# A change to a kernel

A Trainium2 kernel in raw Bass. Each change is traced through the code before it is run; then its result is given, and at the end why.

## The inputs

From the reference program:

~~~python
D_MODEL = 1024
BATCH = 1
SEQ = 512
DEPTH = 2
N_MIXERS = 2
HEAD_DIM_A = 64
DIL_GROUPS = ((128, 1), (512, 4), (2048, 16))
HEADS_PER_GROUP_A = 6
N_HEADS_A = HEADS_PER_GROUP_A * len(DIL_GROUPS)
WIDTH_A = N_HEADS_A * HEAD_DIM_A
N_BUCKETS = 32
T5_MAX_DISTANCE = 1024
N_HEADS_B = 16
QK_NOPE_DIM = 64
QK_ROPE_DIM = 32
V_HEAD_DIM = 64
Q_LORA_RANK = 256
KV_LORA_RANK = 128
WIDTH_B = N_HEADS_B * V_HEAD_DIM
IN_B = Q_LORA_RANK + KV_LORA_RANK + QK_ROPE_DIM + WIDTH_B
ROPE_THETA = 10000.0
Q_BLOCK = 128
DEPTH_A = (DEPTH + N_MIXERS - 1) // N_MIXERS
DEPTH_B = DEPTH // N_MIXERS
DEEPNORM_ALPHA = (2.0 * DEPTH) ** 0.25
DEEPNORM_BETA = (8.0 * DEPTH) ** -0.25
LN_EPS = 1e-5
RMS_EPS = 1e-6
NEG_INF = -1e30
DEPTH_2 = 4
N_MIXERS_2 = 3
N_CONV_LAYERS = (DEPTH_2 + 2) // 3
N_POOL_LAYERS = (DEPTH_2 + 1) // 3
N_ATTN_LAYERS = DEPTH_2 // 3
CONV_WIDTH = 3
POOL_WINDOWS = (2, 4, 8, 16)
N_POOL_GROUPS = len(POOL_WINDOWS)
POOL_GROUP_CH = D_MODEL // N_POOL_GROUPS
def setup_inputs(seed=0):
    out = dict(first_inputs(seed))
    for name, value in second_inputs(seed + 1).items():
        if name != "x":
            out[name + "_2"] = value
    return out
def setup_inputs(seed=0):
    import zlib
    import numpy as np
    out = dict(_drawn_inputs(seed))
    spreads = {}
    factors = {'rel_bias': 8.0,
     'ada_b': 8.0,
     'a_w_in': 3.252,
     'a_w_out': 3.664,
     'b_q_norm': 8.0,
     'b_w_uq': 6.154,
     'b_kv_norm': 8.0,
     'lambda_k1_2': 8.0}
    for name, (base, spread) in spreads.items():
        noise = np.random.default_rng([zlib.crc32(name.encode()), seed]).standard_normal(out[name].shape)
        drawn = base * np.exp(spread * noise) if base else spread * noise
        out[name] = __import__('jax').numpy.asarray(drawn.astype(out[name].dtype))
    for name, factor in factors.items():
        out[name] = (out[name] * factor).astype(out[name].dtype)
    return out
~~~

## The kernel

This version passes the check below. Parts that the changes do not touch are left out, as marked.

~~~python
import math
from contextlib import ExitStack
import numpy as np
import concourse.bass as bass
from concourse import mybir
from concourse.alu_op_type import AluOpType as ALU
ACT = mybir.ActivationFunctionType
AX = mybir.AxisListType
F32 = mybir.dt.float32
F32R = mybir.dt.float32r
P = 128
S = 512
D = 1024
KD = D // P
QB = S // P
GROUPS = ((128, 1), (512, 4), (2048, 16))
NG = len(GROUPS)
HPG = 6
HA = HPG * NG
DA = 64
# ... lines 21 to 30 left out
DC = 128
# ... lines 32 to 44 left out
RING = 4
# ... lines 46 to 51 left out
A_CH = 13
# ... lines 53 to 71 left out
BASE = {}
_n = 0
for _name, _k in STAGES:
    BASE[_name] = _n
# ... lines 76 to 78 left out
COLS = {}
# ... lines 80 to 84 left out
N_COLS = _n
# ... lines 86 to 109 left out
def norm_col(layer, which, t):
    return COLS["norm_g"] + (layer * 4 + which) * KD + t
class Chain:
    def __init__(self, eng, sem):
        self.eng, self.sem, self.base, self.n = eng, sem, 0, 0
# ... lines 115 to 118 left out
    def later(self, ins):
        self.n += 1
        ins.then_inc(self.sem, 1)
# ... lines 122 to 136 left out
def build(nc, stream, ada_w, xT, cols, table, onehot, rope, inv_count, windows, ada_late, out):
# ... lines 138 to 145 left out
    u_hi = sb("u_hi", [P, KD, S], F32R)
    u_lo_at = place["at"]
    u_lo = sb("u_lo", [P, KD, S], F32R)
# ... lines 149 to 155 left out
    par = sb("par", [P, N_COLS])
    mod = sb("mod", [P, 48])
    sc = sb("sc", [P, KD])
    ident = sb("ident", [P, P])
# ... lines 160 to 171 left out
    tmp = sb("tmp", [P, 4, S])
    def region(start=0):
        at = {"n": arena + start}
# ... lines 175 to 241 left out
    ps = nc.alloc_psum_tensor("ps", [P, 8, S], F32)
# ... lines 243 to 246 left out
    def sem(name):
        return nc.alloc_semaphore(name)
    landed = [sem(f"chunk_landed{i}") for i in range(RING)]
    hi_ready = sem("chunk_hi_ready")
    lo_ready = sem("chunk_lo_ready")
# ... lines 252 to 276 left out
    u_hi_ready = sem("u_hi_ready")
    u_ready = sem("u_ready")
# ... lines 279 to 281 left out
    x_done = sem("x_done")
    sq_ready = sem("sq_ready")
    sq_used = sem("sq_used")
    y_last_sq = sem("last_output_squared")
# ... lines 286 to 291 stand in the diff
    ln_sq_used = sem("norm_squares_added")
    ln_sum = sem("norm_rest_summed")
    ln_d = sem("norm_rest_mean")
    ln_sq_summed = sem("norm_squares_summed")
# ... lines 296 to 349 left out
    c_half_out = sem("last_head_half_ready")
    c_bank_read = sem("head_projection_read")
    c_v_half = sem("head_values_half_done")
# ... lines 353 to 358 stand in the diff
        sp.dma_start(w_raw[:, slot, :], stream[c]).then_inc(landed[slot], 16)
    def split_hi(act, c0, step=0):
        slot = c0 % RING
        act.wait_ge(landed[slot], 16 * (c0 // RING + 1) + step * (16 // RING))
        if c0 >= RING:
            act.wait_ge(chunk_used, c0 - RING + 1 + step)
        nc.scalar.activation(w_hi[:, slot, :], w_raw[:, slot, :], ACT.Copy).then_inc(hi_ready, 1)
    def chunk_tiles(slot, t):
        return w_hi[:, slot, t * P:(t + 1) * P], w_lo[:, slot, t * P:(t + 1) * P]
    def product(o, w, v, start, stop):
        nc.tensor.matmul(o, w[0], v[0], start=start, stop=False)
        nc.tensor.matmul(o, w[0], v[1], start=False, stop=False)
        return nc.tensor.matmul(o, w[1], v[0], start=False, stop=stop)
    def u_parts(k):
        return u_hi[:, k, :], u_lo[:, k, :]
    def m_parts(k):
        return m_hi[:, k, :], m_lo[:, k, :]
    def group(pe, o, c0, step, tiles, before=None, done=None, start=True, stop=True):
        seen = None
        for n, (c, t, parts) in enumerate(tiles):
            if c != seen:
                if t == 0:
                    pe.wait_ge(lo_ready, c0 + c + 1 + step)
# ... lines 382 to 385 left out
            mm = product(o, chunk_tiles((c0 + c) % RING, t), parts, start and n == 0, stop and last)
            if last and done is not None:
# ... lines 388 to 390 left out
    def group_high_first(pe, o, c, parts):
        pe.wait_ge(hi_ready, c + 1)
        for k in range(KD):
            for j in range(2):
                nc.tensor.matmul(o, chunk_tiles(c % RING, k)[0], parts(k)[j], start=k == 0 and j == 0, stop=False)
        pe.wait_ge(lo_ready, c + 1)
        for k in range(KD):
            mm = nc.tensor.matmul(o, chunk_tiles(c % RING, k)[1], parts(k)[0], start=False, stop=k == KD - 1)
        mm.then_inc(chunk_used, 1)
    def x_square_tile(t):
        return sq[:, t % 2, :] if t % 4 < 2 else tmp[:, t % 2, :]
# ... lines 402 to 404 left out
    def block_sums(pe, b, src, first, last):
        for r in range(QB):
            mm = pe.matmul(bank(b, P, at=r * P), src[:, r * P:(r + 1) * P], ones[:, :],
                           start=first and r == 0, stop=last and r == QB - 1)
        return mm
    def summed(b):
        return bank(b).rearrange("p (r e) -> p r e", r=QB)[:, :, 0]
    def keep_busy(pe, b, count, width):
# ... lines 413 to 432 stand in the diff
    def dve_rs(dve, ch, n, dst):
        dve.wait_ge(dev_ready, n)
        ch(nc.vector.reciprocal(dst, dst))
    class Tally(dict):
        def up(self, name, k=1):
            self[name] = self.get(name, 0) + k
            return self[name]
    with nc.Block() as block:
        @block.sync
        def _(sp):
# ... lines 443 to 455 left out
            def load_bands(jp, hh):
# ... lines 457 to 459 left out
                for b in range(QB):
                    r = slice(32 * b, 32 * b + 32)
# ... lines 462 to 474 left out
            def four(i):
                for s in range(RING):
                    if not is_first(i):
                        sp.wait_ge(lo_ready, i * RING + s - RING + 1)
# ... lines 479 to 501 left out
            for t in range(KD):
                sp.wait_ge(x_done, X_DONE_BEFORE_LAST + t + 1)
# ... lines 504 to 506 left out
        def _(pool):
            nc.gpsimd.memset(ident[:, :], 0.0).then_inc(consts_made, 1)
# ... lines 509 to 514 left out
            def four(i):
                for s in range(RING):
                    pool.wait_ge(hi_ready, i * RING + s + 1)
                    for half in (slice(0, CW // 2), slice(CW // 2, CW)):
                        ins = nc.gpsimd.tensor_tensor(w_lo[:, s, half], w_raw[:, s, half], w_hi[:, s, half].bitcast(F32),
                                                      ALU.subtract)
                    ins.then_inc(lo_ready, 1)
            rounds(pool, N_CHUNKS // RING, four)
        @block.tensor
        def _(pe):
# ... lines 525 to 527 left out
            def turn(o, src):
                return pe.transpose(o, src, ident[:, :])
# ... lines 530 to 536 left out
            def spread_column(b, c0):
                for r in range(QB):
                    mm = pe.matmul(bank(b, P, at=r * P), bass.AP(col, c0 + r, [[32, P], [0, P]]), ident[:, :],
# ... lines 540 to 544 left out
            def layernorm_sums(layer):
# ... lines 546 to 552 left out
                pe.wait_ge(ln_sq_ready, KD * (layer + 1))
                block_sums(pe, 6, sq[:, 1, :], False, True).then_inc(ln_sq_summed, 1)
                pe.wait_ge(ln_d, layer + 1)
                spread_column(4, 4)
# ... lines 557 to 566 stand in the diff
                            pe.wait_ge(lo_ready, c0 + j + 1)
                        product(bank(j), chunk_tiles((c0 + j) % RING, k), u_parts(k), k == 0, False)
                for j in range(4):
                    for k in range(KD - late, KD):
                        if j == 0:
                            pe.wait_ge(u_ready, n["u"] - KD + k + 1)
                        mm = product(bank(j), chunk_tiles((c0 + j) % RING, k), u_parts(k), False, k == KD - 1)
                    mm.then_inc(chunk_used, 1)
                    if j == 2 and squares:
                        pe_sums(pe, n.up("acc"), acc[:, :])
            n.up("u", KD)
            def turn_rows(t):
# ... lines 579 to 581 left out
                for c in range(2):
                    w, o = slice(c * P, (c + 1) * P), bank(7 - t % 2, 1, at=480 + c)
# ... lines 584 to 587 left out
            def first_tile(k):
                pe.wait_ge(u_ready, k + 1)
                for j in range(4):
                    if k == 0:
                        pe.wait_ge(lo_ready, BASE["a_in"] + j + 1)
                    mm = product(bank(j), chunk_tiles((BASE["a_in"] + j) % RING, k), u_parts(k),
# ... lines 594 to 635 left out
            def a_values(jp):
# ... lines 637 to 640 left out
                c0 = BASE["a_in"] + A_CH * jp + 2 * NG
                for k in range(KD):
                    c, at = c0 + k // 2, k % 2 * NG * P
                    if k % 2 == 0:
                        pe.wait_ge(lo_ready, c + 1)
# ... lines 646 to 669 left out
            def a_scores(i):
# ... lines 671 to 681 left out
                product(bank(4 + i % 2), q[0], (ka_hi[r, 0, :], ka_lo[r, 0, :]), True, True).then_inc(s_done, 1)
# ... lines 683 to 738 left out
            def a_out_tile(m, k):
                tile = KA * m + k
                c, at = BASE["a_out"] + tile // TPC, tile % TPC
                if at == 0 or k == 0:
                    pe.wait_ge(lo_ready, c + 1)
                return product(bank(m % 4), chunk_tiles(c % RING, at), (ma_hi[:, k, :], ma_lo[:, k, :]),
# ... lines 745 to 755 left out
            for m in range(2, KD):
# ... lines 757 to 760 left out
                    if (KA * m + k) % TPC == TPC - 1 and k < KA - 1:
                        mm.then_inc(chunk_used, 1)
                mm.then_inc(chunk_used if m == KD - 1 else grp_done, 1)
# ... lines 764 to 770 stand in the diff
                    pe.wait_ge(gate_ready, G0 + g - 1)
                group(pe, bank(5 + g % 2), BASE["b_gate"] + g, 0, [(0, k, u_parts(k)) for k in range(KD)])
                if g == 1:
                    pe_sums(pe, n.up("acc"), acc[:, :])
# ... lines 775 to 793 left out
            def b_scores(i):
# ... lines 795 to 804 left out
                product(bank(4 + i % 3), q, k, True, True).then_inc(s_done, 1)
# ... lines 806 to 825 left out
            pe.wait_ge(lo_ready, BASE["b_v"] + 1)
# ... lines 827 to 852 left out
            def out8(base, count0, tile_ready, order=tuple(range(KD)), after_third=None):
                for k in order:
                    tile_ready(k)
                    for m in range(2):
                        if k == order[0]:
                            pe.wait_ge(lo_ready, base + m + 1)
# ... lines 859 to 869 left out
            def ffn(layer):
                opening(BASE[f"up{layer}"], True)
# ... lines 872 to 878 left out
                def up(it):
                    for f in range(2):
                        pe.wait_ge(h_done, layer * KF + (2 if f == 0 and is_first(it) else 3 + f) + 2 * it)
                        column(4 + f, 2 - 2 * f, 4 * it)
                rounds(pe, (KF - 4) // 2, up)
                def down(it):
                    first = is_first(it)
                    for j in range(4):
                        if not first:
                            pe.wait_ge(out_evac, OUT_BEFORE_FFN[layer] + 4 * it + j - 3)
                        h_last = lambda k: pe.wait_ge(h_done, layer * KF + max(k + 1, KF - 2))
                        group(pe, bank(DOWN_BANKS[j]), BASE[f"down{layer}"] + 3 * j, it * 12,
# ... lines 891 to 899 stand in the diff
                        if not (first and c < 2):
                            pe.wait_ge(conv_read, which * KD + 4 * it + c - 1)
                        for j in range(3):
                            if first and 3 * c + j < 4:
                                continue
                            group(pe, bank(3 * (c % 2) + j), BASE[f"conv_in{which}"] + 3 * c + j, it * 12,
# ... lines 906 to 909 left out
                pe_factor(pe, n)
            conv(0)
            ffn(0)
            def pool_project(g, b):
                slot, w0 = (BASE["pool"] + g // 2) % RING, g % 2 * S
                at = slice(b * P, (b + 1) * P)
                for k in range(2):
                    w = slice(w0 + 2 * P * k, w0 + 2 * P * (k + 1))
                    mm = product(bank(POOL_Z_BANKS[4 * (g // 2) + b], 2 * P, at=2 * P * (g % 2)),
                                 (u_hi[:, 2 * g + k, at], u_lo[:, 2 * g + k, at]),
# ... lines 920 to 922 left out
            for k in range(KD):
                pe.wait_ge(u_ready, n["u"] - KD + k + 1)
                sum_x_columns(k, 7)
                g = k // 2
                if k % 2:
                    pe.wait_ge(lo_ready, BASE["pool"] + g // 2 + 1)
# ... lines 929 to 982 left out
            def c_values(hd, half):
                unit = 6 * hd + 4 + half
                pe.wait_ge(c_bank_read, unit - 1 if hd else 1 + half)
                c0 = BASE["c_in"] + 6 * hd + 4
                for b in (2 * half, 2 * half + 1):
                    at = slice(b * P, (b + 1) * P)
                    for k in range(KD):
                        c, t = c0 + k // 4, k % 4
                        if k % 4 == 0:
                            pe.wait_ge(lo_ready, c + 1)
# ... lines 993 to 1001 left out
            def c_scores(hd, b):
# ... lines 1003 to 1005 left out
                for j in range(2):
# ... lines 1007 to 1009 left out
                    product(bank(5 + j), q, k, True, True).then_inc(s_done, 1)
# ... lines 1011 to 1029 left out
            def c_out_heads(m, k0, k1):
                if k0 == 0:
                    pe.wait_ge(lo_ready, BASE["c_out"] + m + 1)
# ... lines 1033 to 1108 left out
        def _(act):
# ... lines 1110 to 1154 left out
            def copy_bias(half):
                lo, hi = 2 * S * half, min(A_BIAS, 2 * S * (half + 1))
                act.wait_ge(bias_done, half + 1)
                nc.scalar.activation(bias_sb[0:HA, lo:hi],
                                     ps[0:HA, 4:6, :].rearrange("p a b -> p (a b)")[:, 0:hi - lo],
                                     ACT.Copy).then_inc(bias_copied, 1)
            for t in range(KD):
# ... lines 1162 to 1170 left out
                if t >= 2:
                    act.wait_ge(u_ready, t - 1)
                for dst in (u_hi[:, t, :], tmp[:, t % 2, :]):
                    nc.scalar.activation(dst, x[:, t, :], ACT.Identity, scale=mod[:, 8 + t:9 + t],
                                         bias=mod[:, t:t + 1]).then_inc(u_hi_ready, 1)
# ... lines 1176 to 1180 left out
            nc.scalar.activation(bias_sb[0:HC, A_BIAS_AT:], ps[0:HC, 4:6, :].rearrange("p a b -> p (a b)"),
                                 ACT.Copy).then_inc(bias_copied, 1)
# ... lines 1183 to 1189 left out
            def a_parts(jp, g, which):
# ... lines 1191 to 1195 left out
                if which:
                    ins = nc.scalar.activation(ka_hi[:, g, :], bank(b), ACT.Copy)
                else:
                    ins = nc.scalar.activation(qa_hi[:, g, :], bank(b), ACT.Copy, scale=DA ** -0.5)
                ins.then_inc(a_hi_ready, 1)
# ... lines 1201 to 1207 left out
            def a_tanh(jp, g):
# ... lines 1209 to 1212 left out
                nc.scalar.activation(tmp[:, 3, :], bank(A_GATE_BANKS[g]), ACT.Tanh, scale=0.5).then_inc(gate_tanh, 1)
# ... lines 1214 to 1217 left out
            def a_turned(i):
# ... lines 1219 to 1221 left out
                nc.scalar.activation(pta[:, i % 2, :], ps[:, 0:2, :].rearrange("p a b -> p (a b)")[:, 0:A_COLS],
                                     ACT.Copy).then_inc(t_evac, 1)
            def a_output_hi(k):
                nc.scalar.activation(ma_hi[:, k, :], ya[:, k, :], ACT.Copy).then_inc(ma_hi_ready, 1)
            for jp in range(NJ):
# ... lines 1227 to 1234 left out
                for b in range(QB):
# ... lines 1236 to 1239 left out
                    nc.scalar.activation(va[:, b, :], bank(A_V_BANKS[b], NG * P), ACT.Copy).then_inc(v_ready, 1)
# ... lines 1241 to 1274 left out
            def layernorm_parts(layer, stage, next_ada, next_scaled):
# ... lines 1276 to 1278 left out
                begin(stage)
                act.wait_ge(ln_var, layer + 1)
                nc.scalar.activation(col[:, 12:12 + QB], col[:, 12:12 + QB], ACT.Sqrt,
                                     bias=eps_ln[:, 0:1]).then_inc(dev_ready, 1)
# ... lines 1283 to 1289 stand in the diff
                nc.scalar.activation(x_square_tile(t) if t else acc[:, :], x[:, t, :], ACT.Square).then_inc(sq_ready, 1)
                if t == KD - 1:
# ... lines 1292 to 1302 stand in the diff
                    else:
                        x_square(t)
                    if windows_at is not None and t >= windows_at:
                        g = t - windows_at
                        act.wait_ge(win_landed, 16)
                        nc.scalar.activation(win[:, g, :], win_raw[:, g, :], ACT.Copy).then_inc(win_ready, 1)
            layernorm_parts(0, "b_lat", True, None)
# ... lines 1310 to 1315 left out
            for j in range(5):
                chunk("b_lat", j)
            for g in range(NPAIR):
# ... lines 1319 to 1322 left out
                nc.scalar.activation(tmp[:, 3, :], bank(5 + g % 2), ACT.Tanh, scale=0.5).then_inc(gate_tanh, 1)
# ... lines 1324 to 1326 left out
            def b_keys(p):
                act.wait_ge(grp_done, GRP0 + 2 * p + 2)
                for hh in range(2):
                    r = slice(64 * hh, 64 * hh + 64)
                    nc.scalar.activation(kb_hi[r, p % 2, hh, :], ps[r, 7, :], ACT.Copy).then_inc(k_hi_ready, 1)
            def b_query_hi(p, hh):
                act.wait_ge(q_read, 2 * p + hh + 1)
                nc.scalar.activation(qb_hi[:, p % 2, hh, :], tmp[:, hh, :], ACT.Copy).then_inc(q_hi_ready, 1)
            def b_output_hi(p):
                act.wait_ge(o_evac, O0 + 2 * p + 2)
                nc.scalar.activation(m_hi[:, p, :], tmp[:, 2 + p % 2, :], ACT.Copy).then_inc(mb_hi_ready, 1)
# ... lines 1338 to 1347 left out
            for j in range(2 * QB):
# ... lines 1349 to 1353 left out
                nc.scalar.activation(vb[:, b, half * S:(half + 1) * S], bank(j % 4), ACT.Copy).then_inc(v_ready, 1)
            chunk("b_v", 0)
            b_exp(0)
            for i in range(NB_BLOCKS):
# ... lines 1358 to 1363 left out
                nc.scalar.activation(ptb[:, i % 3, :, :].rearrange("p k e -> p (k e)"), bank(i % 2),
                                     ACT.Copy).then_inc(t_evac, 1)
# ... lines 1366 to 1394 left out
            def finish(nxt, stage):
# ... lines 1396 to 1399 left out
                nc.scalar.activation(col[:, 12:12 + QB], summed(7), ACT.Sqrt, bias=eps_rms[:, 0:1],
                                     scale=1.0 / D).then_inc(dev_ready, 1)
# ... lines 1402 to 1406 left out
            def ffn(layer, nxt, stage=None):
                def up(it):
                    first = is_first(it)
                    for f in range(2):
                        if not first:
                            chunk(f"up{layer}", 2 * f, 4 * it)
                        elif f == 0:
                            for c in range(3):
                                chunk(f"up{layer}", c, 0)
                            dev_of_added(rs_x, eps_rms)
                            chunk(f"up{layer}", 3, 0)
                        act.wait_ge(g_scaled, layer * KF + 2 * it + f + 1)
                        nc.scalar.activation(tmp[:, f, :], tmp[:, f, :], ACT.Silu).then_inc(g_silu, 1)
                        if not first:
                            chunk(f"up{layer}", 2 * f + 1, 4 * it)
# ... lines 1422 to 1434 left out
            def conv(which, nxt, stage):
                def in_body(it):
                    first = is_first(it)
# ... lines 1438 to 1448 left out
            nc.scalar.activation(col[:, 24:24 + QB], summed(7), ACT.Sqrt, bias=eps_rms[:, 0:1],
                                 scale=1.0 / D).then_inc(dev_ready, 1)
            act.wait_ge(pool_rs, 1)
            for q in range(2 * QB):
# ... lines 1453 to 1456 left out
                nc.scalar.activation(m_hi[:, q, :], bank(POOL_Z_BANKS[q]), ACT.Copy,
                                     scale=col[:, 24 + q % QB:25 + q % QB]).then_inc(z_hi_ready, 1)
# ... lines 1459 to 1464 left out
            nc.scalar.activation(col[:, 12:12 + QB], summed(7), ACT.Sqrt, bias=eps_rms[:, 0:1],
                                 scale=1.0 / D).then_inc(dev_ready, 1)
# ... lines 1467 to 1485 left out
            def c_norm(hd):
# ... lines 1487 to 1490 left out
                nc.scalar.activation(col[:, 12:12 + QB], summed(7), ACT.Sqrt, bias=eps_rms[:, 0:1],
                                     scale=1.0 / (2 * DC)).then_inc(dev_ready, 1)
# ... lines 1493 to 1529 left out
        def _(dve):
# ... lines 1531 to 1540 left out
            def ada_rows(t):
# ... lines 1542 to 1547 left out
                for k in range(1, KD - ADA_PE):
                    ins = nc.vector.scalar_tensor_tensor(out=a, in0=ada_ring[:, slot, k, :], scalar=sc[:, k:k + 1], in1=a,
# ... lines 1550 to 1584 left out
            def late_rows(c):
# ... lines 1586 to 1588 left out
                if k == 0:
                    if r >= 2:
                        dve.wait_ge(late_turned, r - 1)
                    ins = nc.vector.tensor_scalar(a, late_ring[:, slot, :], sc[:, 0:1], None, ALU.mult)
                else:
                    ins = nc.vector.scalar_tensor_tensor(out=a, in0=late_ring[:, slot, :], scalar=sc[:, k:k + 1], in1=a,
# ... lines 1595 to 1655 left out
            def a_output_lo(k):
                dve.wait_ge(ma_hi_ready, k + 1)
                nc.vector.tensor_tensor(ma_lo[:, k, :], ya[:, k, :], ma_hi[:, k, :].bitcast(F32),
                                        ALU.subtract).then_inc(m_split, 1)
# ... lines 1660 to 1698 left out
            def less_first_mean(m):
                nc.vector.tensor_tensor(x[:, m, :], x[:, m, :], tmp[:, 0, :], ALU.subtract).then_inc(x_done, 1)
# ... lines 1701 to 1703 left out
            def add_norm_square(layer, m):
                dve.wait_ge(ln_sq_ready, KD * layer + m + 1)
                nc.vector.tensor_tensor(acc2[:, :], acc2[:, :], sq[:, m % 2, :], ALU.add).then_inc(ln_sq_used, 1)
                dve.wait_ge(ln_sq_used, (KD - 2) * layer + m)
            def residual(m, layer, b):
                g0 = 24 * layer + 16 + m
                nc.vector.scalar_tensor_tensor(out=x[:, m, :], in0=bank(b), scalar=mod[:, g0:g0 + 1], in1=x[:, m, :],
                                               op0=ALU.mult, op1=ALU.add).then_inc(out_evac, 1)
# ... lines 1712 to 1714 left out
                elif m == 1:
                    nc.vector.tensor_tensor(acc[:, :], x[:, 0, :], x[:, 1, :], ALU.add).then_inc(acc_ready, 1)
                    residual_scaled(2)
                elif m == 2:
# ... lines 1719 to 1722 left out
                    dve.wait_ge(x_done, n["xd"])
                    ch(nc.vector.tensor_tensor(acc[:, :], x[:, 0, :], x[:, 1, :], ALU.add))
                    ch(add_to_sum(2))
                elif m == 3:
                    residual_less_mean(4)
                    less_first_mean(3)
                    dve.wait_ge(x_done, n["xd"])
# ... lines 1730 to 1740 left out
            def layernorm(layer, nxt_scaled):
# ... lines 1742 to 1747 left out
                nc.vector.scalar_tensor_tensor(out=c, in0=summed(6), scalar=1.0 / D, in1=dd, op0=ALU.mult,
                                               op1=ALU.subtract).then_inc(ln_var, 1)
# ... lines 1750 to 1755 left out
                for t in range(KD):
                    g0, b0 = COLS["ln_g"] + 8 * layer + t, COLS["ln_b"] + 8 * layer + t
                    v = x[:, t, :] if nxt_scaled is None else tmp[:, 2 + t % 2, :]
                    ch(nc.vector.scalar_tensor_tensor(out=v, in0=x[:, t, :], scalar=par[:, g0:g0 + 1],
                                                      in1=bank(5), op0=ALU.mult, op1=ALU.mult))
                    if nxt_scaled is not None:
                        v = v.rearrange("p (r b a) -> p a b r", r=4, b=4)
                        next_parts(nxt_scaled, t)
                    ins = nc.vector.tensor_scalar(x[:, t, :], v, par[:, b0:b0 + 1], None, ALU.add)
                    ins.then_inc(x_done, 1)
                    n.up("xd")
                    if nxt_scaled is None and t:
# ... lines 1768 to 1770 left out
                if nxt_scaled is None:
                    first_lo(KD - 1)
                    n.up("u", KD)
                    dve.wait_ge(u_ready, n["u"])
                next_parts(nxt_scaled, KD)
            def add_square(dst, t, last):
                dve.wait_ge(sq_ready, n.up("sq"))
                nc.vector.tensor_tensor(dst[:, :], dst[:, :], sq[:, t % 2, :], ALU.add).then_inc(sq_used, 1)
# ... lines 1779 to 1790 stand in the diff
                dve.wait_ge(sq_ready, n.up("sq", 2 if t == 1 else 1))
                nc.vector.tensor_tensor(acc[:, :], acc[:, :], x_square_tile(t),
                                        ALU.add).then_inc(sq_used, 2 if t == 1 else 1)
# ... lines 1794 to 1805 stand in the diff
                    add_x_square(2)
                elif added and t == KD:
                    for k in range(3, KD):
                        add_x_square(k)
# ... lines 1810 to 1820 left out
            c0 = BASE["b_lat"]
            for j in range(3):
                dve.wait_ge(chunk_used, c0 + j + 1)
                ch(nc.vector.tensor_copy(lat[:, j, :], bank(j)))
            ch(nc.vector.tensor_tensor(tmp[:, 0, :], lat[:, 0, :], lat[:, 0, :], ALU.mult))
            ch(nc.vector.tensor_tensor(tmp[:, 1, :], lat[:, 1, :], lat[:, 1, :], ALU.mult))
            nc.vector.tensor_tensor(acc[:, :], tmp[:, 0, :], tmp[:, 1, :], ALU.add).then_inc(acc_ready, 1)
            nc.vector.tensor_tensor(sq[:, 0, :], lat[:, 2, :], lat[:, 2, :], ALU.mult).then_inc(acc_ready, 1)
            def b_gate(g):
                dve.wait_ge(gate_tanh, VE0 + g + 1)
                nc.vector.scalar_tensor_tensor(out=ggb[:, g, :], in0=tmp[:, 3, :], scalar=1.0, in1=bank(5 + g % 2),
                                               op0=ALU.add, op1=ALU.mult).then_inc(gate_ready, 1)
            def normed(hi, lo, src, g0, factor, at):
# ... lines 1834 to 1837 left out
            dve.wait_ge(chunk_used, c0 + 5)
# ... lines 1839 to 1865 left out
            def b_query_lo(p, hh):
                dve.wait_ge(q_hi_ready, 2 * p + hh + 1)
                nc.vector.tensor_tensor(qb_lo[:, p % 2, hh, :], tmp[:, hh, :], qb_hi[:, p % 2, hh, :].bitcast(F32),
                                        ALU.subtract).then_inc(q_evac, 1)
            def b_key_lo(p, hh):
                dve.wait_ge(k_hi_ready, 2 * p + hh + 1)
                r = slice(64 * hh, 64 * hh + 64)
                ins = nc.vector.tensor_tensor(kb_lo[r, p % 2, hh, :], ps[r, 7, :], kb_hi[r, p % 2, hh, :].bitcast(F32),
                                              ALU.subtract)
                ins.then_inc(k_evac, 1) if hh else ch(ins)
# ... lines 1876 to 1880 left out
            def b_output_lo(p):
                dve.wait_ge(mb_hi_ready, p + 1)
                nc.vector.tensor_tensor(m_lo[:, p, :], tmp[:, 2 + p % 2, :], m_hi[:, p, :].bitcast(F32),
                                        ALU.subtract).then_inc(m_split, 1)
# ... lines 1885 to 1930 left out
            residual_scaled(0)
            for m in range(KD):
                dve.wait_ge(chunk_used, BASE["b_out"] + m + 1)
# ... lines 1934 to 1957 stand in the diff
                n.up("out")
                if m < KD - 1:
                    nc.vector.tensor_copy(y[:, m, :], bank(b)).then_inc(out_evac, 1)
# ... lines 1961 to 1965 left out
            def ffn(layer, nxt):
                rs_of_x()
                def column(fi, at, f, step):
                    c1 = BASE[f"up{layer}"] + 2 * fi + 2 * step
                    dve.wait_ge(chunk_used, c1 + 1)
                    nc.vector.tensor_tensor(tmp[:, f, :], bank(at), rs_x[:, :], ALU.mult).then_inc(g_scaled, 1)
                    dve.wait_ge(chunk_used, c1 + 2)
                    ch(nc.vector.tensor_tensor(tmp[:, 2 + f, :], bank(at + 1), rs_x[:, :], ALU.mult))
                    dve.wait_ge(g_silu, layer * KF + fi + 1 + step)
                    ch(nc.vector.tensor_tensor(tmp[:, 2 + f, :], tmp[:, 2 + f, :], tmp[:, f, :], ALU.mult))
                    parts(h_hi[:, fi + step, :], h_lo[:, fi + step, :], tmp[:, 2 + f, :], h_done)
                for fi, at in enumerate((0, 2, 4, 0)):
                    column(fi, at, fi % 2, 0)
                def up(it):
                    for f in range(2):
                        column(4 + f, 2 - 2 * f, f, 2 * it)
# ... lines 1982 to 1991 left out
            def conv(which, layer, nxt):
                rs_of_x()
                def in_body(it):
                    for c in range(4):
                        ci = 4 * it + c
                        c1 = BASE[f"conv_in{which}"] + 3 * ci
                        for j in range(3):
                            dve.wait_ge(chunk_used, c1 + j + 1)
                            ins = nc.vector.tensor_tensor(cv[:, j, :], bank(3 * (c % 2) + j), rs_x[:, :], ALU.mult)
                            ins.then_inc(conv_read, 1) if j == 2 else ch(ins)
# ... lines 2002 to 2013 left out
                        nc.vector.tensor_tensor(m_lo[:, ci, :], cv[:, 2, :], m_hi[:, ci, :].bitcast(F32),
                                                ALU.subtract).then_inc(conv_done, 1)
# ... lines 2016 to 2026 left out
            for q in range(2 * QB):
                dve.wait_ge(z_hi_ready, q + 1)
                nc.vector.scalar_tensor_tensor(out=m_lo[:, q, :], in0=bank(POOL_Z_BANKS[q]),
                                               scalar=col[:, 24 + q % QB:25 + q % QB], in1=m_hi[:, q, :].bitcast(F32),
                                               op0=ALU.mult, op1=ALU.subtract).then_inc(pool_in, 1)
# ... lines 2032 to 2043 left out
            def c_queries(hd, j):
# ... lines 2045 to 2052 left out
                ins = nc.vector.tensor_tensor(qc_lo[:, hd % 2, j, :], tmp[:, j, :],
                                              qc_hi[:, hd % 2, j, :].bitcast(F32), ALU.subtract)
                ins.then_inc(q_evac, 1) if j else ch(ins)
            def c_keys(hd, j):
# ... lines 2057 to 2063 left out
                ins = nc.vector.tensor_tensor(kc_lo[:, hd % 2, j, :], tmp[:, 2 + j, :],
                                              kc_hi[:, hd % 2, j, :].bitcast(F32), ALU.subtract)
                ins.then_inc(k_evac, 1) if j else ch(ins)
            def c_values(hd, half):
# ... lines 2068 to 2072 left out
                for b in (2 * half, 2 * half + 1):
                    ins = nc.vector.tensor_scalar(vc[:, b, :], bank(unit % 2, 2 * P, at=2 * P * (b % 2)),
                                                  col[:, 24 + b:25 + b], None, ALU.mult)
                    ins.then_inc(c_bank_read, 1) if b % 2 else ch(ins)
                if half:
                    nc.vector.memset(col[:, 29:30], 0.0).then_inc(v_ready, 1)
            def c_maxima(hd, b):
                if b == 0:
                    dve.wait_ge(band_c_landed, 16 * (hd + 1))
                for j in range(2):
# ... lines 2083 to 2085 left out
                    nc.vector.tensor_tensor_reduce(pc[:, b % 2, j, :], bank(5 + j), band_c[:, hd % 2, o0:o0 + S], 1.0,
                                                   -3.0e38, ALU.add, ALU.max, col[:, j:j + 1]).then_inc(s_read, 1)
                dve.wait_ge(s_read, R1 + 8 * hd + 2 * b + 2)
                nc.vector.tensor_scalar(col[:, 2:4], col[:, 0:2], -1.0, None, ALU.mult).then_inc(m_ready, 1)
            def c_probs(hd, b):
# ... lines 2091 to 2094 left out
                nc.vector.scalar_tensor_tensor(out=pc[:, b % 2, 0, :], in0=pc[:, b % 2, 1, :],
                                               scalar=col[:, 10:11], in1=pc[:, b % 2, 0, :], op0=ALU.mult,
                                               op1=ALU.add).then_inc(p_ready, 1)
# ... lines 2098 to 2104 left out
            def c_outputs(hd):
                ch.sync()
                dve.wait_ge(c_spread, hd + 1)
                for e in range(2):
# ... lines 2109 to 2111 left out
                    ins = nc.vector.tensor_tensor(m_lo[:, k, :], tmp[:, e, :], m_hi[:, k, :].bitcast(F32),
# ... lines 2113 to 2199 left out
def _constants():
# ... lines 2201 to 2224 left out
    for g, w in enumerate(POOLS):
        for b in range(QB):
            first = max(0, P * b - 8)
# ... lines 2228 to 2234 left out
def kernel(**inputs):
# ... lines 2236 to 2304 left out
    late = np.concatenate([w[i, :, :, j].reshape(KD, P, D) for i, j in ((0, 2), (1, 0), (1, 1), (1, 2))])
# ... lines 2306 to 2326 left out
~~~

## The check

Each version is built for the chip and then run in the instruction-level simulator with its race detector on. The run must end, and the outputs must be finite and agree with the reference within bounds. A version can fail by a data race, a semaphore race, a deadlock, NaN or inf, wrong values, a read of memory that it has not written, or a refusal by the build. The simulator fills memory that was never written with NaN and refuses most reads of bytes that still belong to an earlier tile.

## Change 1, to the kernel above

~~~diff
--- before.py
+++ after.py
@@ -286,6 +286,9 @@
     y_sums = sem("output_square_columns")
     y_factor = sem("output_factor_columns")
     y_spread = sem("output_factor_spread")
+    x_half = sem("x_first_half_done")
+    u_hi_half = sem("u_hi_first_half_ready")
+    u_half = sem("u_first_half_ready")
     ln_first_sum = sem("norm_first_tiles_summed")
     ln_mean0 = sem("norm_provisional_mean")
     ln_sq_ready = sem("norm_squares_ready")
@@ -353,6 +356,9 @@
     rsx_turned = sem("rs_x_turned")
     rsx_col = sem("rs_x_column_ready")
     out_stored = sem("out_stored")
+    HALF = S // 2
+    HALVED = 3
+    halves = (slice(0, HALF), slice(HALF, S))
     def bank(b, n=S, p0=0, p1=P, at=0):
         return ps[p0:p1, b, at:at + n]
     def load_chunk(sp, c, slot):
@@ -413,20 +419,28 @@
         for _ in range(count):
             pe.matmul(bank(b, width), ones[:, :], bass.AP(ident, 0, [[P, P], [0, width // P], [1, P]]),
                       start=True, stop=True)
-    def pe_factor(pe, n):
+    def pe_factor(pe, n, halved=True):
         pe.wait_ge(acc_ready, n.up("acc"))
         block_sums(pe, 7, acc, True, False)
         pe.wait_ge(y_last_sq, n.up("last"))
         block_sums(pe, 7, sq[:, 1, :], False, True).then_inc(y_sums, 1)
-        pe_spread(pe, n)
-    def pe_spread(pe, n):
+        pe_spread(pe, n, halved)
+    def pe_spread(pe, n, halved=True):
         keep_busy(pe, 5, 2, 2 * P)
         pe.wait_ge(y_factor, n.up("fin"))
         for b in range(QB):
             r = bass.AP(col, 12 + b, [[32, P], [0, P]])
-            mm = pe.matmul(bank(6, P, at=b * P), r, ident[:, :], start=True, stop=True)
-        mm.then_inc(y_spread, 1)
-        keep_busy(pe, 5, 6, 2 * P)
+            if halved:
+                o = bank(4 + b // 2, P, at=(b + 2) % 4 * P)
+            else:
+                o = bank(6, P, at=b * P)
+            mm = pe.matmul(o, r, ident[:, :], start=True, stop=True)
+            if b == QB - 1 or (halved and b == 1):
+                mm.then_inc(y_spread, 1)
+        if halved:
+            keep_busy(pe, 6, 3, 2 * P)
+        else:
+            keep_busy(pe, 5, 6, 2 * P)
     def act_dev(act, n, dst, width, eps, b=7):
         act.wait_ge(sums_done, n)
         nc.scalar.activation(dst, bank(b), ACT.Sqrt, bias=eps[:, 0:1], scale=1.0 / width).then_inc(dev_ready, 1)
@@ -557,10 +571,22 @@
                 pe.wait_ge(ln_factor, layer + 1)
                 spread_column(5, 12)
                 keep_busy(pe, 3, 5, 2 * P)
-            def opening(c0, squares):
+            def opening(c0, squares, halved=True):
                 n.up("u", KD)
                 late = 2
-                for k in range(KD - late):
+                first = HALVED if halved else 0
+                for k in range(first):
+                    for h, w in enumerate(halves):
+                        if h:
+                            pe.wait_ge(u_ready, n["u"] - KD + k + 1)
+                        else:
+                            pe.wait_ge(u_half, n.up("uh"))
+                        for j in range(4):
+                            if k == 0 and h == 0:
+                                pe.wait_ge(lo_ready, c0 + j + 1)
+                            product(bank(j, HALF, at=HALF * h), chunk_tiles((c0 + j) % RING, k),
+                                    (u_hi[:, k, w], u_lo[:, k, w]), k == 0 and h == 0, False)
+                for k in range(first, KD - late):
                     pe.wait_ge(u_ready, n["u"] - KD + k + 1)
                     for j in range(4):
                         if k == 0:
@@ -764,7 +790,7 @@
                 if m == 2:
                     layernorm_first()
             layernorm_sums(0)
-            opening(BASE["b_lat"], False)
+            opening(BASE["b_lat"], False, False)
             group(pe, bank(4), BASE["b_lat"] + 4, 0, [(0, k, u_parts(k)) for k in range(KD)])
             for g in range(NPAIR):
                 if g >= 2:
@@ -891,9 +917,9 @@
                               [(k // TPC, k % TPC, (h_hi[:, k, :], h_lo[:, k, :])) for k in range(KF)],
                               before=h_last if first and j == 0 else None)
                 rounds(pe, 2, down)
-                pe_factor(pe, n)
+                pe_factor(pe, n, layer in (1, 2))
             def conv(which):
-                opening(BASE[f"conv_in{which}"], True)
+                opening(BASE[f"conv_in{which}"], True, which == 1)
                 def in_body(it):
                     first = is_first(it)
                     for c in range(4):
@@ -1283,7 +1309,7 @@
                 if next_ada:
                     ada_parts()
                 if next_scaled is not None:
-                    scaled_parts(*next_scaled)
+                    scaled_parts(*next_scaled, halved=False)
             def x_square_to_add(t):
                 if t >= 5:
                     act.wait_ge(sq_used, n.get("squ", 0) + t - 3)
@@ -1292,11 +1318,17 @@
                     n.up("squ", KD)
             def dev_of_added(dst, eps):
                 act_dev(act, n.up("sums"), dst[:, :], D, eps)
-            def scaled_parts(layer, which, windows_at=None):
+            def scaled_parts(layer, which, windows_at=None, halved=True):
                 for t in range(KD):
+                    g0 = norm_col(layer, which, t)
+                    rest = slice(0, S)
+                    if halved and windows_at is None and t < HALVED:
+                        first, rest = halves
+                        act.wait_ge(x_half, n.up("xh"))
+                        nc.scalar.activation(u_hi[:, t, first], x[:, t, first], ACT.Copy,
+                                             scale=par[:, g0:g0 + 1]).then_inc(u_hi_half, 1)
                     act.wait_ge(x_done, n.up("xd"))
-                    g0 = norm_col(layer, which, t)
-                    nc.scalar.activation(u_hi[:, t, :], x[:, t, :], ACT.Copy,
+                    nc.scalar.activation(u_hi[:, t, rest], x[:, t, rest], ACT.Copy,
                                          scale=par[:, g0:g0 + 1]).then_inc(u_hi_ready, 1)
                     if windows_at is None:
                         x_square_to_add(t)
@@ -1779,12 +1811,16 @@
                 dve.wait_ge(sq_used, n["sq"])
                 if last:
                     nc.vector.tensor_copy(col[:, 31:32], dst[:, 0:1]).then_inc(acc_ready, 1)
-            def scaled_tile(layer, which, t):
-                dve.wait_ge(u_hi_ready, n.up("u_hi"))
+            def scaled_tile(layer, which, t, w=slice(0, S)):
+                if w == halves[0]:
+                    dve.wait_ge(u_hi_half, n.up("u_hih"))
+                else:
+                    dve.wait_ge(u_hi_ready, n.up("u_hi"))
                 g0 = norm_col(layer, which, t)
-                nc.vector.scalar_tensor_tensor(out=u_lo[:, t, :], in0=x[:, t, :], scalar=par[:, g0:g0 + 1],
-                                               in1=u_hi[:, t, :].bitcast(F32), op0=ALU.mult,
-                                               op1=ALU.subtract).then_inc(u_ready, 1)
+                ins = nc.vector.scalar_tensor_tensor(out=u_lo[:, t, w], in0=x[:, t, w], scalar=par[:, g0:g0 + 1],
+                                                     in1=u_hi[:, t, w].bitcast(F32), op0=ALU.mult,
+                                                     op1=ALU.subtract)
+                ins.then_inc(u_half if w == halves[0] else u_ready, 1)
             def add_x_square(t):
                 if t > 1:
                     dve.wait_ge(sq_used, n["sq"])
@@ -1794,12 +1830,14 @@
                 if t == KD - 1:
                     dve.wait_ge(sq_used, n["sq"])
                     nc.vector.tensor_copy(col[:, 31:32], acc[:, 0:1]).then_inc(acc_ready, 1)
-            def next_parts(nxt, t):
+            def next_parts(nxt, t, w=slice(0, S)):
                 if nxt is None:
                     return
                 layer, which, added = nxt
                 if t >= 1:
-                    scaled_tile(layer, which, t - 1)
+                    scaled_tile(layer, which, t - 1, w)
+                if w == halves[0]:
+                    return
                 if added and t == 4:
                     add_x_square(1)
                 elif added and t == 6:
@@ -1934,24 +1972,31 @@
                 residual(m, 1, m % 4)
             layernorm(1, (0, 0, True))
             def finish(layer, which, nxt):
-                f = n.up("fin")
+                halved = nxt is not None and nxt[2]
                 c = col[:, 12:12 + QB]
                 dve.wait_ge(dev_ready, n.up("dev"))
                 nc.vector.reciprocal(c, c).then_inc(y_factor, 1)
-                dve.wait_ge(y_spread, f)
-                factor = bank(6)
-                def scaled_y(t):
+                whole = slice(0, S)
+                units = [(t, w) for t in range(KD) for w in (halves if halved and t < HALVED else (whole,))]
+                if halved:
+                    factor = ps[:, 4:6, :].rearrange("p a b -> p (a b)")[:, HALF:HALF + S]
+                else:
+                    factor = bank(6)
+                def scaled_y(t, w):
+                    if t == 0:
+                        dve.wait_ge(y_spread, n.up("spread"))
                     g0 = norm_col(layer, which, t)
-                    ch.later(nc.vector.scalar_tensor_tensor(out=tmp[:, 2 + t % 2, :], in0=y[:, t, :],
-                                                            scalar=par[:, g0:g0 + 1], in1=factor, op0=ALU.mult,
+                    ch.later(nc.vector.scalar_tensor_tensor(out=tmp[:, 2 + t % 2, w], in0=y[:, t, w],
+                                                            scalar=par[:, g0:g0 + 1], in1=factor[:, w], op0=ALU.mult,
                                                             op1=ALU.mult))
-                scaled_y(0)
-                for t in range(KD):
+                scaled_y(*units[0])
+                for i, (t, w) in enumerate(units):
                     ch.sync()
-                    nc.vector.tensor_tensor(x[:, t, :], x[:, t, :], tmp[:, 2 + t % 2, :], ALU.add).then_inc(x_done, 1)
-                    if t + 1 < KD:
-                        scaled_y(t + 1)
-                    next_parts(nxt, t + 1)
+                    ins = nc.vector.tensor_tensor(x[:, t, w], x[:, t, w], tmp[:, 2 + t % 2, w], ALU.add)
+                    ins.then_inc(x_half if w == halves[0] else x_done, 1)
+                    if i + 1 < len(units):
+                        scaled_y(*units[i + 1])
+                    next_parts(nxt, t + 1, w)
             def rs_of_x():
                 dve_rs(dve, ch, n.up("dev"), rs_x[:, :])
             def evac_y(m, b):
~~~

### Trace

1. The diff in order.
   - Semaphores `x_half`, `u_hi_half`, `u_half` are added, with `HALF`=256, `HALVED`=3 and `halves`.
   - `pe_factor`/`pe_spread` take `halved`. The spread factor moves from bank 6 to bank 4 columns 256-511 and bank 5 columns 0-255, `y_spread` gets two increments, and the trailing `keep_busy` moves to bank 6.
   - `opening` multiplies tiles 0-2 in two column halves. The `b_lat` and conv 0 calls pass False.
   - ffn's `pe_factor` gets `layer in (1, 2)`.
   - ACT `scaled_parts` splits `u_hi` for t<3, and `layernorm_parts` turns that off.
   - DVE `scaled_tile`, `next_parts` and `finish` take a column slice.

2. Spread counts. The PE loop for halved runs b=0 (bank 4 at 256), b=1 (bank 4 at 384, `y_spread`+1), b=2 (bank 5 at 0), b=3 (bank 5 at 128, +1). Not halved: bank 6, one increment at b=3. DVE calls `n.up("spread")` in `scaled_y` only when t==0, which is units (0,h0) and (0,h1) when halved and one unit otherwise. From s, the waits are s+1 and s+2, or s+1. Equal totals, provided both sides agree on halved.

3. Do both sides agree? DVE: `nxt is not None and nxt[2]`. The printed calls show conv(0), ffn(0), then the pool. conv(0) leads to ffn 0, whose opening passes squares=True: PE default True. ffn(0) leads to the pool, which takes its sums through `sum_x_columns` and not `acc`: PE passes False. ffn 1 and ffn 2 pass True, and ffn 3 False with nothing after it. Conv 1's opening is halved, and it is fed by ffn 2. The calls for the pool output and the c attention are left out; the default is True, which fits a following ffn. ACT tests `windows_at is None`, and that same test selects `x_square_to_add`, the added form. The three rules pick the same stages in the printed code; the literal `nxt` tuples are left out.

4. Factor view on DVE. `ps[:, 4:6, :]` flattened, columns 256..767. `factor[:, 0:256]` is bank 4 at 256-511, and `factor[:, 256:512]` is bank 5 at 0-255. Block b=0 lands at factor column 0, b=1 at 128, b=2 at 256, b=3 at 384: the right order. Units t>=3 read across both banks; the Trainium skill's advanced-details page says that one instruction may read multiple PSUM banks. It is the only PSUM tensor input of the instruction.

5. Does DVE read a bank while PE writes it? (0,h0) reads bank 4 after the first increment, with PE in bank 5. (0,h1) reads bank 5 after the second. PE then runs `keep_busy(pe, 6, 3, 2 * P)`, in neither. The earlier `keep_busy(pe, 5, 2, ...)` precedes the spread on PE, and the PSUM writes of matmuls land in issue order. Bank 4 is newly overwritten, but only after `y_factor`, which DVE raises behind the evacuations, and the square sums have been consumed by then. Bank 6 was written at this same point before the change.

6. Later PE writes to banks 4 and 5. ffn's third column uses `at`=4 and conv continues at bank(3+1). Both follow `opening`, whose last tile waits `u_ready` for k=7. DVE raises that in `next_parts(nxt, 8)`, behind the `ch.sync()` that waits for `scaled_y(7)`. All factor reads are complete by then.

7. Accumulation in `opening`, bank j. k=0,h=0 has start=True on columns 0-255. The skill's PSUM page has the first matmul clear bits for the whole 2 KiB bank on the written quadrants. k=0,h=1 is start=False on columns 256-511: bits clear, so its first matmul overwrites and the next two add. Is any half cleared later? k=1, k=2 and the full-width k=3..5 and 6,7 carry start=False. For k>=3 `k == 0` is never true, so neither the start nor the `lo_ready` wait is repeated; the latter was done at k=0,h=0. Stop falls on k=7. Every column receives eight tiles.

8. DVE/ACT/PE handshake, unit by unit.
   - i=0: `ch.sync`, add x[0,h0], `x_half` 1; `scaled_y(0,h1)`; `next_parts(1,h0)` waits `u_hi_half` 1, writes `u_lo[0,h0]`, `u_half` 1, returns early.
   - ACT waits `x_half` 1, writes `u_hi[0,h0]`, waits `x_done` 1, writes `u_hi[0,h1]`, then squares the full tile.
   - i=1: add x[0,h1], `x_done`; `scaled_y(1,h0)`; tile 0 h1 waits `u_hi_ready`, raises `u_ready`.
   - i=5: (2,h1), `scaled_y(3,whole)`, tile 2 finished.
   - i=6: (3,whole), `next_parts(4)` writes tile 3, then reaches the `t == 4` square add once.
   - i=10: (7,whole), no further `scaled_y`, `next_parts(8)`.
   There are still eight each of `x_done`, `u_hi_ready` and `u_ready`, so `n["u"]` and `X_DONE_BEFORE_LAST` hold. The half semaphores get three each and are waited three times.

9. Can this lock? DVE waits for ACT's h0 only after raising its `x_half`. ACT waits `x_done` only after writing h0, and DVE reaches that add after the `u_hi_half` wait. ACT's `sq_used` waits begin at t=5 with the old adds. PE consumes in the same sequence. No cycle.

10. Data hazards. ACT reading x[t,h0] while DVE writes x[t,h1] touches disjoint columns. The full square follows both `x_half` and `x_done`. PE reading `u_hi`/`u_lo` h0 waits `u_half`, behind DVE's `u_hi_half` wait, while ACT and DVE write h1. `tmp[2,h0]` is rewritten by `scaled_y(2,h0)` at i=3, after the i=0 add, which ACT has observed and DVE has waited back from. Old PE reads of `u` precede the spread, and x_half follows it.

11. Slice comparison: `slice(0,512) == slice(0,256)` is False and `w == halves[0]` is True only for h0. The layernorm path passes whole slices and its ACT call has `halved=False`, matching `opening` for conv 0. `b_lat` is also unhalved.

12. Does c_in use `opening`? Its call is left out. If it bypassed it, `uh` would trail by three, but the printed lines do not show that; its values are chunks 4 and 5 of each head, which fits an opening of four chunks.

13. No fault follows from the printed lines. The riskiest access is the DVE read of the factor in banks 4/5 against PE's next writes there, closed by `u_ready` for k=7 together with `ch.sync()`. The remaining risk is agreement of the unseen pool and c-attention callers. The forecast is a pass.

Verdict before the run: it passes the check (chance of passing: 84 in 100).

### Result

The version passed the check.

## Why change 1 passed

A near version deadlocked:

~~~text
DeadlockException: Deadlock detected!
simulate(): machine quiescent with 23 timeline(s) still parked — deadlock:
  core 0 I-13421: parked on SemWait { wait: SyncWait { sync_type: semaphore, id: 157, ant_name: Some("x_first_half_done"), wait_mode: sem_ge_imm, wait_value: Some(1), wait_reg: None }, receive_overhead_ns: 8 }
  core 0 I-16446: parked on SemWait { wait: SyncWait { sync_type: semaphore, id: 145, ant_name: Some("u_hi_ready"), wait_mode: sem_ge_imm, wait_value: Some(33), wait_reg: None }, receive_overhead_ns: 7 }
[cut]
~~~

From that version to this one:

~~~diff
--- before.py
+++ after.py
@@ -1310,5 +1310,5 @@
                     ada_parts()
                 if next_scaled is not None:
-                    scaled_parts(*next_scaled)
+                    scaled_parts(*next_scaled, halved=False)
             def x_square_to_add(t):
                 if t >= 5:
@@ -1319,9 +1319,9 @@
             def dev_of_added(dst, eps):
                 act_dev(act, n.up("sums"), dst[:, :], D, eps)
-            def scaled_parts(layer, which, windows_at=None):
+            def scaled_parts(layer, which, windows_at=None, halved=True):
                 for t in range(KD):
                     g0 = norm_col(layer, which, t)
                     rest = slice(0, S)
-                    if windows_at is None and t < HALVED:
+                    if halved and windows_at is None and t < HALVED:
                         first, rest = halves
                         act.wait_ge(x_half, n.up("xh"))
~~~

The split needs its producer and consumers to agree at every stage. The easiest place to break it is conv 0, whose input comes from `layernorm(1, (0, 0, True))` and not from `finish`.

The printed increment of `x_half` is in DVE's `finish`: `ins.then_inc(x_half if w == halves[0] else x_done, 1)`. `layernorm` raises only `x_done` for each whole tile and calls `next_parts(nxt_scaled, t)` with the default whole slice, which waits for `u_hi_ready`. ACT must therefore not wait for `x_half` there. `scaled_parts(*next_scaled, halved=False)` keeps it off, and PE matches with `which == 1`, False for conv 0.

The near version lacks that argument and tests only `windows_at is None and t < HALVED`. ACT then reaches `act.wait_ge(x_half, n.up("xh"))` at the layernorm. The message shows a park on `x_first_half_done` for 1, so no half had ever been counted, and another on `u_hi_ready` for 33. These are likely ACT at tile 0 and DVE's `scaled_tile(..., 0)`: ACT waits before writing `u_hi`, and DVE cannot reach the later `finish` that would raise `x_half`. The message does not name the engines.

The deciding rule, that every wait needs a reachable increment, comes from the code and the message.

On a chip. No chip run of this version is shown, and a pass in the simulator leaves that open.

The trace in hindsight. The forecast was right. Step 11 decided it: the layernorm passes whole slices, ACT has `halved=False`, and conv 0's `opening` is unhalved.

Step 3 is false where it says "ACT tests `windows_at is None`". The code tests `halved and windows_at is None and t < HALVED`. The short form is the near version's rule, and it would pick conv 0 against DVE and PE; step 11 supplies the missing term.

Step 9's "No cycle" covers only the `finish` path. Recounting gives 11 units, three half increments and eight whole ones per halved stage, as step 8 implies.

Steps 3 and 12 rested on left-out callers, and step 5's bank 4 claim partly on left-out waits. The pass settles those doubts for the simulator.

To carry over. When a handshake is split into halves in code shared by several stages, list every producer that feeds the consumer, here `finish` and `layernorm`, and check that each raises the new semaphore or that the consumer's flag is off for it.
